# A change to a kernel

A Trainium2 kernel in Tile for eight cores. Each change is traced through the code before it is run; then its result is given, and at the end why.

## The inputs

From the reference program:

~~~python
D_MODEL = 1024
BATCH = 1
SEQ = 256
DEPTH = 2
CTX_LEN = 256
GRID_W = 64
POOL_GROUPS = 4
POOL_WINDOWS = (2, 4, 8, 16)
POOL_GROUP_DIM = 64
POOL_WIDTH = POOL_GROUPS * POOL_GROUP_DIM
NA_HEADS = 4
NA_HEAD_DIM = 64
NA_WIDTH = NA_HEADS * NA_HEAD_DIM
NA_WIN_ROWS = 8
NA_WIN_COLS = 16
NA_QCOLS = 16
NA_KCOLS = NA_QCOLS + NA_WIN_COLS
SGU_GROUPS = 4
SGU_GROUP_DIM = 64
SGU_WIDTH = SGU_GROUPS * SGU_GROUP_DIM
SGU_CHUNK = 128
MLA_HEADS = 4
MLA_Q_RANK = 256
MLA_KV_RANK = 128
MLA_NOPE_DIM = 64
MLA_ROPE_DIM = 32
MLA_V_DIM = 64
MLA_WIDTH = MLA_HEADS * MLA_V_DIM
MLA_SCALE = (MLA_NOPE_DIM + MLA_ROPE_DIM) ** -0.5
ROPE_BASE = 10000.0
ATTN_Q_BLOCK = 128
MIX_WIDTH = POOL_WIDTH + NA_WIDTH + SGU_WIDTH + MLA_WIDTH
IN_A = POOL_WIDTH
IN_B = 3 * NA_WIDTH
IN_C = 2 * SGU_WIDTH
IN_D = MLA_Q_RANK + MLA_KV_RANK + MLA_ROPE_DIM
OFF_B = IN_A
OFF_C = OFF_B + IN_B
OFF_D = OFF_C + IN_C
IN_WIDTH = OFF_D + IN_D
N_EXPERTS = 16
N_EXPERT_GROUPS = 4
TOP_K = 2
D_EXPERT = 256
~~~

The reference program's inputs, by name, type and shape, before any split over the cores:

~~~text
x: bfloat16 [1, 256, 1024]
c: bfloat16 [1, 1024]
ctx: bfloat16 [1, 256, 1024]
c_ctx: bfloat16 [1024]
ada_w: bfloat16 [2, 1024, 6144]
ada_b: bfloat16 [2, 6144]
norm1_g: bfloat16 [2, 1024]
norm2_g: bfloat16 [2, 1024]
w_in: bfloat16 [2, 1024, 1952]
w_out: bfloat16 [2, 1024, 1024]
pool_w: bfloat16 [2, 4, 64, 64]
pool_s: bfloat16 [2, 256]
na_rpb: bfloat16 [2, 4, 15, 31]
sgu_norm_g: bfloat16 [2, 256]
sgu_w: bfloat16 [2, 4, 128, 128]
sgu_b: bfloat16 [2, 4, 128]
mla_q_norm_g: bfloat16 [2, 256]
mla_w_uq: bfloat16 [2, 256, 384]
mla_kv_norm_g: bfloat16 [2, 128]
mla_w_ukv: bfloat16 [2, 128, 512]
router_w: bfloat16 [1024, 16]
router_b: bfloat16 [16]
moe_w_gate: bfloat16 [2, 16, 1024, 256]
moe_w_up: bfloat16 [2, 16, 1024, 256]
moe_w_down: bfloat16 [2, 16, 256, 1024]
final_g: bfloat16 [1024]
~~~

## The kernel

This version passes the check below. Parts that the changes do not touch are left out, as marked.

~~~python
import numpy as np
import ml_dtypes
import concourse.bass as bass
from concourse import mybir
BF = mybir.dt.bfloat16
HF = mybir.dt.float16
F32 = mybir.dt.float32
ACTF = mybir.ActivationFunctionType
ALU = mybir.AluOpType
AX = mybir.AxisListType
G8 = [list(range(8))]
EPS = 1e-6
# ... lines 13 to 66 left out
def kernel(tc, ins, outs):
# ... lines 68 to 74 left out
    cst_d = nc.inline_tensor(cst_np, name="cst_tab")
# ... lines 76 to 79 left out
    V, S, P, T, Y = nc.vector, nc.scalar, nc.gpsimd, nc.tensor, nc.sync
    def act(out, in_, func, **kw):
        return nc.scalar.activation(out=out, in_=in_, func=func, **kw)
    import contextlib
    with contextlib.ExitStack() as es:
        sb = es.enter_context(tc.sbuf_pool(name="sb", bufs=1))
        wk = es.enter_context(tc.sbuf_pool(name="wk", bufs=2))
        pb = es.enter_context(tc.psum_pool(name="pb", bufs=4))
        pz = es.enter_context(tc.psum_pool(name="pz", bufs=4))
        def t_(shape, dt, name, tag=None):
            return sb.tile(shape, dt, name=name, tag=tag) if tag else sb.tile(shape, dt, name=name)
# ... lines 91 to 95 left out
        def big(name):
            return pb.tile([128, 512], F32, name=name, tag="big")
        def small(name):
            return pz.tile([128, 512], F32, name=name, tag="small")
        def after(inst, prev):
# ... lines 101 to 138 stand in the diff
            wt = t_([128, 8, 192], BF, f"wt_{l}")
            W3.append(w3), WT.append(wt)
            for n, (dst, base) in enumerate(((w3[:, :, 0:64], 256), (w3[:, :, 64:128], 1024), (wt[:, :, 128:192], 1280), (wt[:, :, 0:64], 768), (wt[:, :, 64:128], 0))):
                if n == 1 and mid is not None:
                    mid()
                q = Y.dma_start(out=dst, in_=hd(l, base))
# ... lines 145 to 155 stand in the diff
        V.memset(eps[:], EPS)
        lnm = t_([128, 1], F32, "lnm")
        V.memset(lnm[:], -0.5 * float(np.log(96.0)))
        c40 = t_([128, 1], F32, "c40")
        V.memset(c40[:], 40.0)
        psc = pz.tile([128, 2], BF, name="psc", tag="small")
        T.transpose(psc[:], crow[:], idb[0:2, 0:2])
        cT = t_([128, 2], F32, "cT")
        V.tensor_copy(out=cT[:], in_=psc[:])
        ce = t_([128, 2], F32, "ce")
        V.tensor_scalar(out=ce[:], in0=cT[:], scalar1=-80.0, scalar2=None, op0=ALU.max)
        act(ce[:], ce[:], ACTF.Exp, scale=-1.0)
        V.tensor_scalar(out=ce[:], in0=ce[:], scalar1=1.0, scalar2=None, op0=ALU.add)
# ... lines 169 to 179 stand in the diff
        class Modulation:
            def __init__(self, l, c0, c1):
                self.l, self.c0, self.c1, self.n = l, c0, c1, c1 - c0
            def partial(self):
                l, c0, n = self.l, self.c0, self.n
                ps = small("psm")
                for o in range(n):
                    T.matmul(ps[:, 2 * o : 2 * o + 2], ada[l][:, 128 * (c0 + o) : 128 * (c0 + o) + 128], sc[:], start=True, stop=True)
                mine = w_([128, 96], F32, "mine")
                V.tensor_copy(out=mine[:, 0 : 2 * n], in_=ps[:, 0 : 2 * n])
                self.every = every = t_([128, 8, 96], F32, f"ev{l}{c0}", tag="ev")[:, :, 0 : 2 * n]
                with tc.collective(replica_groups=G8, shared_outs=[every], sems=1) as cc:
                    (recv,) = cc.sems
                    inc = cc.remote_dma_broadcast_einops(every, mine[:, 0 : 2 * n], remote_sem=recv, repeat="R p f -> S p R f")
                    cc.wait_inc(recv, inc, acquire=[every])
                    sent.append(cc.last_trigger)
# ... lines 196 to 212 left out
        def bc(ap, n=32):
            return ap.unsqueeze(2).to_broadcast([128, ap.shape[1], n])
        def inv_rms_a(x):
            sq = w_([128, 8, 32], BF, "sq")
            ms = small("ms")
            for hf in range(2):
                act(sq[:, 4 * hf : 4 * hf + 4], x[:, 4 * hf : 4 * hf + 4], ACTF.Square)
# ... lines 220 to 222 left out
        def inv_rms_b(ms):
            lr = w_([128, 32], F32, "lr")
            act(lr[:], ms[:, 0:32], ACTF.Ln, scale=1.0 / 1024, bias=eps[:])
            act(lr[:], lr[:], ACTF.Exp, scale=-0.5)
            return lr[:].unsqueeze(1).to_broadcast([128, 8, 32])
        class Norm:
            def __init__(self, x, a, b):
                self.x, self.a, self.b = x, a, b
            def stats(self):
                self.ms = inv_rms_a(self.x)
                self.t1 = w_([128, 8, 32], F32, "t1")
                V.tensor_tensor(out=self.t1[:], in0=self.x[:], in1=bc(self.a), op=ALU.mult)
                self.lrb = inv_rms_b(self.ms)
# ... lines 236 to 244 stand in the diff
                (recv,) = cc.sems
                inc = cc.remote_dma_broadcast_einops(every[:], hb[:], remote_sem=recv, repeat="R p k t -> S p k R t")
                cc.wait_inc(recv, inc, acquire=[every[:]])
                sent.append(cc.last_trigger)
            return every
        def a2a(out, in_, stream):
            with tc.collective(replica_groups=G8, shared_outs=[out], sems=1, stream=stream) as cc:
                (recv,) = cc.sems
                inc = cc.remote_dma_broadcast_einops(out, in_, remote_sem=recv, rearrange="R p S f -> S p R f")
                cc.wait_inc(recv, inc, acquire=[out])
                sent.append(cc.last_trigger)
        STR = ("lat", "ctx")
        xT = [t_([128, 8, 32], F32, f"xT{v}") for v in range(2)]
        XN, psx = [], []
        def plain(v):
            psx.append(pz.tile([128, 8, 32], BF, name=f"psx{v}", tag="small"))
# ... lines 261 to 280 stand in the diff
        Y.dma_start(out=ukv[:], in_=ins["mla_w_ukv"].rearrange("l p c -> p l c"))
        rope = t_([128, 384], F32, "rope")
        Y.dma_start(out=rope[64:128], in_=rkq_d[bass.ds(s, 1)].rearrange("a p f -> (a p) f"))
        ropek, ropeq = rope[:, 0:256], rope[:, 256:384]
        BA = []
        def load_bias(l):
            ba = t_([128, 2, 4, 64], BF, f"biasa{l}")
            rp = ins["na_rpb"]
            for qr in range(4):
                base = l * 465 + (7 - qr) * 31 + 15 - 63
                src = bass.AP(rp.tensor if hasattr(rp, "tensor") else rp, base, [[1, 64], [31, 4], [1, 64]])
                Y.dma_start(out=ba[64 * (qr % 2) : 64 * (qr % 2) + 64, qr // 2], in_=src)
# ... lines 293 to 300 stand in the diff
                paced(Y.dma_start(out=ada[l][:, c : c + 1024], in_=ins["ada_w"][l, :, c : c + 1024]))
        wo, wg, wu, wd = [], [], [], []
        def load_wo(l):
            o = t_([128, 4, 2, 1024], BF, f"wo{l}")
            src = ins["w_out"][l]
            for hh in range(2):
                for pair, off, base in ((0, 0, 256), (0, 64, 0), (1, 0, 768), (1, 64, 512)):
                    paced(Y.dma_start(out=o[off : off + 64, 2 * hh : 2 * hh + 2, pair, :], in_=src[base + 128 * hh : base + 128 * hh + 128].rearrange("(h p) n -> p h n", p=64)))
            wo.append(o)
        def moe_tiles(l):
            wg.append(t_([128, 2, 8, 256], BF, f"wg{l}", tag="wg"))
            wu.append(t_([128, 2, 8, 256], BF, f"wu{l}", tag="wu"))
            wd.append(t_([128, 2, 2, 1024], BF, f"wd{l}", tag="wd"))
        def load_up(l, e, gate=None):
            for t, nm in ((wg[l], "moe_w_gate"), (wu[l], "moe_w_up")):
                for kk in range(0, 8, 4):
                    q = Y.dma_start(out=t[:, e, kk : kk + 4], in_=ins[nm][l, e].rearrange("(k p) f -> p k f", p=128)[:, kk : kk + 4])
                    if gate is not None:
                        after(q, gate)
                        gate = None
                    paced(q)
# ... lines 322 to 330 left out
        Y.dma_start(out=ws0[:], in_=ins["sgu_w"].rearrange("l g p q -> p (l g) q"))
        smb = t_([4, 64], BF, "smb")
        Y.dma_start(out=smb[0:2], in_=ins["pool_s"][:, :])
        Y.dma_start(out=smb[2:4], in_=ins["sgu_norm_g"][:, :])
        band = t_([128, 2, 128], HF, "band")
        Y.dma_start(out=band[:], in_=band_d[bass.ds(pid, 1)].rearrange("a (k p) f -> p (a k) f", p=128))
        poolw = t_([64, 2, 64], BF, "poolw")
        Y.dma_start(out=poolw[:], in_=ins["pool_w"].rearrange("l g c d -> c (l g) d"))
        sgub = t_([128, 2, 128], BF, "sgub")
        Y.dma_start(out=sgub[64:128], in_=ins["sgu_b"].rearrange("l g q -> g l q").to_broadcast([64, 2, 128]))
# ... lines 341 to 344 left out
        Y.dma_start(out=rw0[:], in_=ins["router_w"].rearrange("(k p) e -> p k e", p=128))
        Y.dma_start(out=rb0[:], in_=ins["router_b"][:].unsqueeze(0).to_broadcast([64, 16]))
        moe_tiles(0)
        load_up(0, 0)
        mod_a.finish()
        pfill = small("fill")
        for _ in range(6):
# ... lines 352 to 360 stand in the diff
        rb = t_([64, 16], F32, "rb")
        def small_tables():
            pss_ = pz.tile([128, 4], BF, name="pssm", tag="small")
            T.transpose(pss_[64:128], smb[:], idb[0:4, 0:4])
            V.tensor_copy(out=sm[64:128], in_=pss_[64:128])
            pst = pz.tile([128, 256], BF, name="pst", tag="small")
            for l in range(2):
                T.transpose(pst[:, 128 * l : 128 * l + 128], ws0[:, l], idb)
            V.tensor_copy(out=wsT[:].rearrange("p l q -> p (l q)"), in_=pst[:])
        def make_bias(l):
            bo = t_([128, 256], BF, f"biaso{l}")
            pfl = pb.tile([128, 2, 4, 64], F32, name=f"pfl{l}", tag="big")
# ... lines 373 to 379 left out
        KEY = {}
        def keyset(l):
            KEY[l] = dict(
                kna=w_([64, 512], HF, "kna"), kml=w_([96, 512], HF, "kml"),
                vml=w_([128, 4, 64], HF, "vml"), tok=w_([128, 4, 128], HF, "tok"))
        QRY = {}
        class InProj:
# ... lines 387 to 390 left out
            def nat(self, k):
                return self.hl[:, k].rearrange("p r t -> p (r t)")
            def halve(self):
                self.hown = hown = w_([128, 8, 128], HF, "hown")
                V.tensor_copy(out=hown[:].rearrange("p k (r t) -> p k r t", t=16), in_=self.hl[:, :, :, bass.ds(s * 16, 16)])
            def ckv(self):
                l, v = self.l, self.v
                self.pa = pa = big("pa")
                for k in range(8):
                    T.matmul(pa[:, 0:256], W4[l][:, k, 256:384], self.nat(k), start=(k == 0), stop=(k == 7))
                self.sqk = w_([128, 256], BF, "sqk")
                act(self.sqk[:], pa[:, 0:256], ACTF.Square)
                self.ckg = w_([128, 256], HF, "ckg")
                if v == 0:
                    act(self.ckg[:], pa[:, 0:256], ACTF.Copy, scale=gqk[:, 4 + l : 5 + l])
                else:
                    V.tensor_scalar(out=self.ckg[:], in0=pa[:, 0:256], scalar1=gqk[:, 4 + l : 5 + l], scalar2=None, op0=ALU.mult)
            def cq(self):
                l = self.l
                hown = self.hown
                self.pc = pc = big("pc")
                for j in range(2):
                    for k in range(8):
                        T.matmul(pc[:, 128 * j : 128 * j + 128], W4[l][:, k, 128 * j : 128 * j + 128], hown[:, k, :], start=(k == 0), stop=(k == 7))
                self.sqq = w_([128, 256], BF, "sqq")
                act(self.sqq[:], pc[:, 0:256], ACTF.Square)
                self.cqg = w_([128, 2, 128], HF, "cqg")
# ... lines 418 to 434 stand in the diff
                T.matmul(pn[:, 0:256], ones[:], sqk[:], start=True, stop=True)
                for j in range(2):
                    T.matmul(pn[:, 256 + j : 257 + j], sqk[:, 128 * j : 128 * j + 128], ones[:, 0:1], start=True, stop=True)
                rk = w_([128, 258], F32, "rk")
                act(rk[:], pn[:, 0:258], ACTF.Ln, scale=1.0 / 128, bias=eps[:])
                act(rk[:], rk[:], ACTF.Exp, scale=-0.5)
                pu = small("pu")
                T.matmul(pu[0:64, 0:256], ukv[:, l, 0:64], ckg[:], start=True, stop=True)
                for j in range(2):
                    T.matmul(pu[:, 256 + 64 * j : 320 + 64 * j], ckg[:, 128 * j : 128 * j + 128], ukv[:, l, 64:128], start=True, stop=True)
# ... lines 445 to 451 stand in the diff
                act(self.qna[:], pc[0:64, 256:384], ACTF.Copy, scale=0.125)
            def q_ml(self):
                l, v, sqq, cqg = self.l, self.v, self.sqq, self.cqg
                pq = small("pq")
                for j in range(2):
                    T.matmul(pq[:, 0:128], ones[:], sqq[:, 128 * j : 128 * j + 128], start=(j == 0), stop=(j == 1))
                for j in range(2):
                    T.matmul(pq[:, 128:256], uq[:, 2 * l + j, :], cqg[:, j], start=(j == 0), stop=(j == 1))
                rq = w_([128, 128], F32, "rq")
                act(rq[:], pq[:, 0:128], ACTF.Ln, scale=1.0 / 256, bias=eps[:])
                act(rq[:], rq[:], ACTF.Exp, scale=-0.5, bias=lnm[:])
                self.qml = qml = w_([96, 128], HF, "qml")
                if v == 0:
                    V.tensor_tensor(out=qml[0:64], in0=pq[0:64, 128:256], in1=rq[0:64], op=ALU.mult)
                    rtq = w_([128, 128], F32, "rtq")
                    V.tensor_tensor(out=rtq[64:128], in0=rq[64:128], in1=ropeq[64:128], op=ALU.mult)
# ... lines 468 to 473 left out
            def sgu(self):
                l, pc, hown = self.l, self.pc, self.hown
                for k in range(8):
                    T.matmul(pc[:, 384:448], hown[:, k, :], WT[l][:, k, 128:192], start=(k == 0), stop=(k == 7))
                xs = t_([128, 192], F32, f"gx{l}{self.v}", tag=f"gx")
                V.tensor_scalar(out=xs[:], in0=pc[:, 256:448], scalar1=-7.5, scalar2=None, op0=ALU.max)
                self.xs = xs
            def gelu(self, step):
# ... lines 482 to 502 left out
            def tok(self, pool):
                l, v, K = self.l, self.v, self.K
                pk = small("pk")
                n = 128 if pool else 64
                for j in range(2):
                    for k in range(8):
                        T.matmul(pk[:, 128 * j : 128 * j + n], self.nat(k)[:, 128 * j : 128 * j + 128], WT[l][:, k, 0:n], start=(k == 0), stop=(k == 7))
                act(K["tok"][:, 2 * v : 2 * v + 2, 0:n], pk[:, 0:256].rearrange("p (j c) -> p j c", j=2)[:, :, 0:n], ACTF.Copy)
        def st(ap):
            return ap.rearrange("p (r t) -> p r t", t=16)
        class Attend:
# ... lines 514 to 516 left out
            def scores(self, ps):
# ... lines 518 to 525 left out
                nm, rs = w4_([128, 1], F32, "nm"), w4_([128, 1], F32, "rs")
# ... lines 527 to 530 left out
            def diag(self):
                rs = self.rs
                V.reciprocal(out=rs[:], in_=rs[:])
                self.dg = w4_([128, 128], HF, "dg")
                V.tensor_scalar(out=self.dg[:], in0=idb, scalar1=rs[:], scalar2=None, op0=ALU.mult)
            def turn(self):
                n = self.n
                pt = big("psT")
                for j in range(n // 128):
                    T.matmul(pt[:, 128 * j : 128 * j + 128], self.pr[:, 128 * j : 128 * j + 128], self.dg[:], start=True, stop=True)
                self.pts = pts = w_([128, 512], HF, "pts")
                half = n // 2
                act(pts[:, 0:half], pt[:, 0:half], ACTF.Copy)
                V.tensor_copy(out=pts[:, half:n], in_=pt[:, half:n])
            def values(self, dst):
                po = small("po")
                nt = self.n // 128
                for j in range(nt):
                    T.matmul(po[0:64, 0:128], self.vt[:, (self.c0 // 128) + j, 0:64], self.pts[:, 128 * j : 128 * j + 128], start=(j == 0), stop=(j == nt - 1))
                V.tensor_copy(out=dst, in_=st(po[0:64, 0:128]))
        BIAS = {}
        class Mix:
            def __init__(self, l, v, I):
                self.l, self.v, self.I = l, v, I
                K = KEY[l]
# ... lines 556 to 558 left out
            def dst(self, pair, off):
                return self.ml[off : off + 64, :, pair, :]
            def pool(self):
                l, v, K = self.l, self.v, KEY[self.l]
                self.pd = pd = small("pd")
                for hf in range(2):
                    T.matmul(pd[0:64, 0:128], K["tok"][:, 2 * v + hf, 64:128], band[:, hf, :], start=(hf == 0), stop=(hf == 1))
                self.dT = w_([64, 128], HF, "dT")
                act(self.dT[:], pd[0:64, 0:128], ACTF.Copy)
            def pool2(self):
                l, pd = self.l, self.pd
                T.matmul(pd[64:128, 128:256], poolw[:, l], self.dT[:], start=True, stop=True)
                V.tensor_scalar(out=self.dst(0, 64), in0=st(pd[64:128, 128:256]), scalar1=sm[64:128, l : l + 1], scalar2=None, op0=ALU.mult)
            def gating(self):
                l = self.l
                pm = small("pm")
                T.matmul(pm[64:128, 0:128], self.I.vg[:], wsT[:, l], start=True, stop=True)
                mx = w_([128, 128], F32, "mx")
                V.scalar_tensor_tensor(out=mx[64:128], in0=pm[64:128, 0:128], scalar=sm[64:128, 2 + l : 3 + l], in1=sgub[64:128, l], op0=ALU.mult, op1=ALU.add)
                V.tensor_tensor(out=self.dst(1, 64), in0=st(mx[64:128]), in1=st(self.I.ge[64:128, 0:128]), op=ALU.mult)
# ... lines 579 to 582 left out
        def gated_add(x, ps, gate):
            tg = w_([128, 4, 32], F32, "tg")
            V.tensor_tensor(out=tg[:], in0=ps.rearrange("p (m t) -> p m t", t=32), in1=bc(gate), op=ALU.mult)
            V.tensor_tensor(out=x, in0=x, in1=tg[:], op=ALU.add)
# ... lines 587 to 593 stand in the diff
                for hf in range(2):
                    pw = small(f"pwo{hf}")
                    for m in range(4 * hf, 4 * hf + 4):
                        i = 0
                        for hh in range(4):
                            for pair in range(2):
                                T.matmul(pw[:, 32 * (m % 4) : 32 * (m % 4) + 32], wo[l][:, hh, pair, 128 * m : 128 * m + 128], mrv[:, hh, pair], start=(i == 0), stop=(i == 7))
# ... lines 601 to 613 stand in the diff
                for k in range(8):
                    T.matmul(pl[0:32, 0:16], self.h2f[:, k, :], rw[:, k, :], start=(k == 0), stop=(k == 7))
                V.tensor_scalar(out=dst, in0=pl[0:32, 0:16], scalar1=-87.0, scalar2=None, op0=ALU.max)
        def route(scr, n):
            def g_(shape, name):
                return w_([64] + shape, F32, name)[0:n]
            act(scr, scr, ACTF.Exp, scale=-1.0)
            V.tensor_scalar(out=scr, in0=scr, scalar1=1.0, scalar2=None, op0=ALU.add)
            V.reciprocal(out=scr, in_=scr)
            bs = g_([4, 2, 2], "bs")
            V.tensor_tensor(out=bs.rearrange("p g a b -> p (g a b)"), in0=scr, in1=rb[0:n], op=ALU.add)
# ... lines 625 to 627 left out
            t1, t2, t3 = g_([4], "tt1"), g_([4], "tt2"), g_([4], "tt3")
# ... lines 629 to 644 left out
            dgt = t_([64, 16, 32], HF, f"dgt{n}", tag="dgt")
            for v in range(n // 32):
                r = slice(32 * v, 32 * v + 32)
                V.tensor_tensor(out=dgt[r], in0=self_[r].unsqueeze(2).to_broadcast([32, 16, 32]),
                                in1=idb[r, r].unsqueeze(1).to_broadcast([32, 16, 32]), op=ALU.mult)
            return dgt
        def route_send(dgt, nv):
            gsnd = t_([128, 8, 2, 64], HF, f"gsnd{nv}", tag="gsnd")
            for v in range(nv):
                r = slice(32 * v, 32 * v + 32)
                pg = small("pgb")
                T.matmul(pg[:], ones[r, :], dgt[r].rearrange("p e t -> p (e t)"), start=True, stop=True)
                act(gsnd[:, :, v], pg[:].rearrange("p (r f) -> p r f", r=8), ACTF.Copy)
            grc = t_([128, 8, 2, 64], HF, f"grc{nv}", tag="grc")
            f = 64 * nv
            if nv == 2:
                a2a(grc[:].rearrange("p r v f -> p r (v f)"), gsnd[:].rearrange("p r v f -> p r (v f)"), None)
            else:
                a2a(grc[:, :, 0], gsnd[:, :, 0], None)
            return [grc[:, :, v] for v in range(nv)]
# ... lines 665 to 673 stand in the diff
            def gate(self):
                self.G = self.mm(wg[self.l], "pg")
            def silu(self):
                se = w_([128, 512], F32, "sil")
                act(se[:], self.G[:], ACTF.Relu, bias=c40[:])
                act(se[:], se[:], ACTF.Exp, scale=-1.0, bias=c40[:])
# ... lines 680 to 695 stand in the diff
                for half in range(2):
                    for mp in range(2):
                        py2 = big("py2")
                        for mi in range(2):
                            m = 4 * half + 2 * mp + mi
                            for j in range(4):
                                T.matmul(py2[:, 256 * mi : 256 * mi + 256], wd[l][:, j // 2, j % 2, 128 * m : 128 * m + 128], hid[:, j, :], start=(j == 0), stop=(j == 3))
                        dsty = ys[half][:, :, 2 * mp : 2 * mp + 2, :].rearrange("p r m t -> p m r t")
                        srcy = py2[:].rearrange("p (m r t) -> p m r t", m=2, t=32)
                        if mp == 0:
                            act(dsty, srcy, ACTF.Copy)
                        else:
# ... lines 708 to 713 stand in the diff
            for half in range(2):
                pys = small("pys")
                for r in range(8):
                    T.matmul(pys[:, 0:128], idb, yr[half][:, r, :], start=(r == 0), stop=(r == 7))
                k = slice(4 * half, 4 * half + 4)
                gated_add(xT[v][:, k], pys[:, 0:128], gate[:, k])
        def modulated(v):
            hl = t_([128, 8, 8, 32], HF, f"h1_0{v}", tag=f"h1{v}")
            for k in range(8):
                d = hl[:, k].rearrange("p r t -> p (r t)")
                x_ = XN[v][:, k].rearrange("p r t -> p (r t)")
                if k in (1, 4, 6):
                    act(d, x_, ACTF.Identity, scale=A1[0][:, k, v : v + 1], bias=MOD[0][:, k, v : v + 1])
                else:
                    V.tensor_scalar(out=d, in0=x_, scalar1=A1[0][:, k, v : v + 1], scalar2=MOD[0][:, k, v : v + 1], op0=ALU.mult, op1=ALU.add)
            return hl
        def hid_(l, v):
            return w_([128, 4, 256], BF, "hid")
        keyset(0)
# ... lines 733 to 806 stand in the diff
        m1.gating()
        m1.na.values(m1.dst(0, 0))
        mr1 = m1.send()
# ... lines 810 to 903 stand in the diff
        hal0 = o0.send()
# ... lines 905 to 922 stand in the diff
        resid(1, 0, yr0)
        x = xT[0]
        sq = w_([128, 8, 32], BF, "sq")
        tf = w_([128, 8, 32], HF, "tf")
        for hf in range(2):
            k = slice(4 * hf, 4 * hf + 4)
            act(sq[:, k], x[:, k], ACTF.Square)
            V.tensor_tensor(out=tf[:, k], in0=x[:, k], in1=bc(vec[:, 128 + 4 * hf : 132 + 4 * hf]), op=ALU.mult)
        ms = small("msf")
        po = [big("pof") for _ in range(2)]
        for k in range(8):
            T.matmul(ms[0:32, 0:1], sq[:, k, :], ones[:, 0:1], start=(k == 0), stop=(k == 7))
        for k in range(8):
            T.matmul(po[k // 4][0:32, 128 * (k % 4) : 128 * (k % 4) + 128], tf[:, k, :], idb, start=True, stop=True)
        fr = w_([32, 1], F32, "fr")
        act(fr[:], ms[0:32, 0:1], ACTF.Ln, scale=1.0 / 1024, bias=eps[0:32])
        act(fr[:], fr[:], ACTF.Exp, scale=-0.5)
        fin = t_([64, 1024], BF, "fin", tag="xrow")[0:32]
        act(fin[:, 0:512], po[0][0:32], ACTF.Copy, scale=fr[:])
        V.tensor_scalar(out=fin[:, 512:1024], in0=po[1][0:32], scalar1=fr[:], scalar2=None, op0=ALU.mult)
        fall = [t_([128, (12, 8)[i], 512], BF, f"fall{i}", tag=("ada", "wd")[i])[0:32, 0:8] for i in range(2)]
        with tc.collective(replica_groups=G8, shared_outs=fall, sems=2, stream="lat") as cc:
            for i in range(2):
                inc = cc.remote_dma_broadcast_einops(fall[i], fin[:, 512 * i : 512 * i + 512], remote_sem=cc.sems[i], repeat="R p f -> S p R f")
# ... lines 947 to 950 left out
~~~

## The check

Each version is built for the chip and then run in the instruction-level simulator with its race detector on. The run must end, and the outputs must be finite and agree with the reference within bounds. A version can fail by a data race, a semaphore race, a deadlock, NaN or inf, wrong values, a read of memory that it has not written, or a refusal by the build. The simulator fills memory that was never written with NaN and refuses most reads of bytes that still belong to an earlier tile. Tile gives a tile its slot at its first write; tiles of one tag take their slots in the order in which the code first writes them, while other ready work may be reordered; a deadlock over slots is found when the kernel is built.

## Change 1, to the kernel above

~~~diff
--- before.py
+++ after.py
@@ -101,38 +101,39 @@
             tc.add_manual_dep(inst.ins, prev.ins.name, mybir.DependencyInfo(mybir.DependencyClass.Sync, mybir.DependencyReason.DATA), reason="load pacing")
         es.enter_context(tc.manual_schedule(engines={mybir.EngineType.PE, mybir.EngineType.DVE, mybir.EngineType.Activation, mybir.EngineType.SP}))
         crow = t_([2, 128], BF, "crow")
+        cst = t_([128, 512], BF, "cst")
+        xrow = t_([64, 1024], BF, "xrow", tag="xrow")
+        ada = [t_([128, 6144], BF, "ada0", tag="ada")]
+        vr1 = t_([96, 128], BF, "vr1")
+        vr2 = t_([40, 128], BF, "vr2")
+        g_r = t_([6, 128], BF, "g_r")
         S.dma_start(out=crow[0:1], in_=ins["c"][:, :])
         Y.dma_start(out=crow[1:2], in_=ins["c_ctx"][:].unsqueeze(0))
-        cst = t_([128, 512], BF, "cst")
-        Y.dma_start(out=cst[:, 0:128], in_=cst_d[:, 0:128])
+        S.dma_start(out=cst[:, 0:128], in_=cst_d[:, 0:128])
         idb, flip, mask = cst[:, 0:128], cst[:, 128:256], cst[:, 256:512]
-        xrow = t_([64, 1024], BF, "xrow", tag="xrow")
-        for i, nm in enumerate(("x", "ctx")):
+        def load_rows(i, nm):
             Y.dma_start(
                 out=xrow[32 * i : 32 * i + 32],
                 in_=ins[nm][0].rearrange("(s r t) d -> s r t d", s=2, r=8)[:, bass.ds(pid, 1)].rearrange("s r t d -> (s r) t d"),
             )
-        ada = [t_([128, 6144], BF, "ada0", tag="ada")]
+        load_rows(0, "x")
         Y.dma_start(out=ada[0][:, 0:2048], in_=ins["ada_w"][0, :, 0:2048])
-        vr1 = t_([96, 128], BF, "vr1")
+        load_rows(1, "ctx")
         S.dma_start(out=vr1[:], in_=ins["ada_b"].rearrange("l (m p) -> (l m) p", p=128))
-        vr2 = t_([40, 128], BF, "vr2")
-        S.dma_start(out=vr2[0:16], in_=ins["norm1_g"].rearrange("l (m p) -> (l m) p", p=128))
-        S.dma_start(out=vr2[16:32], in_=ins["norm2_g"].rearrange("l (m p) -> (l m) p", p=128))
-        S.dma_start(out=vr2[32:40], in_=ins["final_g"].rearrange("(m p) -> m p", p=128))
-        g_r = t_([6, 128], BF, "g_r")
-        S.dma_start(out=g_r[0:4], in_=ins["mla_q_norm_g"].rearrange("l (j p) -> (l j) p", p=128))
-        S.dma_start(out=g_r[4:6], in_=ins["mla_kv_norm_g"][:, :])
         W4, W1, W3, WT = [], [], [], []
         def hd(l, base):
             w = ins["w_in"][l].rearrange("(k p) c -> p k c", p=128)
             return w[:, :, base : base + 256].rearrange("p k (g c) -> p k g c", g=4)[:, :, bass.ds(h, 1), :].rearrange("p k g c -> p k (g c)")
-        def load_win_a(l):
+        def load_win_a(l, mid=None):
             w = ins["w_in"][l].rearrange("(k p) c -> p k c", p=128)
             w4 = t_([128, 8, 416], BF, f"w4_{l}")
             w1 = t_([128, 8, 128], BF, f"w1_{l}")
             W4.append(w4), W1.append(w1)
-            r = [Y.dma_start(out=w4[:, 4 * i : 4 * i + 4], in_=w[:, 4 * i : 4 * i + 4, 1536:1952]) for i in range(2)]
+            r = []
+            for i in range(2):
+                r.append(Y.dma_start(out=w4[:, 4 * i : 4 * i + 4], in_=w[:, 4 * i : 4 * i + 4, 1536:1952]))
+                if i == 0 and mid is not None:
+                    mid()
             return r + [Y.dma_start(out=w1[:, :, 0:64], in_=hd(l, 512))]
         def load_win_b(l, mid=None):
             w3 = t_([128, 8, 128], BF, f"w3_{l}")
@@ -145,11 +146,17 @@
                 if l:
                     paced(q)
         def rope_cols(l):
-            V.tensor_copy(out=W1[l][:, :, 64:96], in_=W4[l][:, :, 384:416])
+            P.tensor_copy(out=W1[l][:, :, 64:96], in_=W4[l][:, :, 384:416])
             for j in range(4):
-                V.tensor_copy(out=W1[l][:, :, 96 + 8 * j : 104 + 8 * j], in_=W4[l][:, :, 384 + 8 * (j ^ 1) : 392 + 8 * (j ^ 1)])
+                P.tensor_copy(out=W1[l][:, :, 96 + 8 * j : 104 + 8 * j], in_=W4[l][:, :, 384 + 8 * (j ^ 1) : 392 + 8 * (j ^ 1)])
         sent = []
-        win_a = load_win_a(0)
+        def vectors():
+            Y.dma_start(out=vr2[0:16], in_=ins["norm1_g"].rearrange("l (m p) -> (l m) p", p=128))
+            Y.dma_start(out=vr2[16:32], in_=ins["norm2_g"].rearrange("l (m p) -> (l m) p", p=128))
+            Y.dma_start(out=vr2[32:40], in_=ins["final_g"].rearrange("(m p) -> m p", p=128))
+            Y.dma_start(out=g_r[0:4], in_=ins["mla_q_norm_g"].rearrange("l (j p) -> (l j) p", p=128))
+            Y.dma_start(out=g_r[4:6], in_=ins["mla_kv_norm_g"][:, :])
+        win_a = load_win_a(0, vectors)
         ones = t_([128, 128], BF, "ones")
         V.memset(ones[:], 1.0)
         eps = t_([128, 1], F32, "eps")
@@ -169,11 +176,7 @@
         V.reciprocal(out=ce[:], in_=ce[:])
         sc = t_([128, 2], HF, "sc")
         V.tensor_tensor(out=sc[:], in0=cT[:], in1=ce[:], op=ALU.mult)
-        psv = pz.tile([128, 96 + 40], BF, name="psv", tag="small")
-        T.transpose(psv[:, 0:96], vr1[:], idb[0:96, 0:96])
-        T.transpose(psv[:, 96:136], vr2[:], idb[0:40, 0:40])
         vec = t_([128, 136], F32, "vec")
-        V.tensor_copy(out=vec[:], in_=psv[:])
         MOD = [t_([128, 48, 2], F32, f"mod{l}") for l in range(2)]
         A1 = [t_([128, 8, 2], F32, f"a1_{l}") for l in range(2)]
         A2 = [t_([128, 8, 2], F32, f"a2_{l}") for l in range(2)]
@@ -236,9 +239,10 @@
             def apply(self, out_h, out_f=None):
                 t1 = self.t1
                 V.tensor_tensor(out=t1[:], in0=t1[:], in1=self.lrb, op=ALU.mult)
-                V.tensor_tensor(out=out_h[:], in0=t1[:], in1=bc(self.b), op=ALU.add)
+                ready = V.tensor_tensor(out=out_h[:], in0=t1[:], in1=bc(self.b), op=ALU.add)
                 if out_f is not None:
                     V.tensor_tensor(out=out_f[:], in0=t1[:], in1=bc(self.b), op=ALU.add)
+                return ready
         def gather_h(hb, name, tag, stream):
             every = t_([128, 8, 8, 32], HF, "hall" + name, tag=tag)
             with tc.collective(replica_groups=G8, shared_outs=[every[:]], sems=1, stream=stream) as cc:
@@ -261,20 +265,24 @@
             for k in range(8):
                 T.transpose(psx[v][:, k, :], xrow[32 * v : 32 * v + 32, 128 * k : 128 * k + 128], idb[32 * v : 32 * v + 32, 32 * v : 32 * v + 32])
             lrb = inv_rms_b(inv_rms_a(psx[v]))
+            act(xT[v][:], psx[v][:], ACTF.Copy)
             xb = w_([128, 8, 32], HF, "hb")
-            V.tensor_tensor(out=xb[:], in0=psx[v][:], in1=lrb, op=ALU.mult)
+            ready.append(V.tensor_tensor(out=xb[:], in0=psx[v][:], in1=lrb, op=ALU.mult))
             XN.append(gather_h(xb, f"x{v}", f"hg{v}", STR[v]))
+        ready = []
         plain(0)
         mod_a.partial()
         plain(1)
+        psv = pz.tile([128, 96 + 40], BF, name="psv", tag="small")
+        T.transpose(psv[:, 0:96], vr1[:], idb[0:96, 0:96])
+        T.transpose(psv[:, 96:136], vr2[:], idb[0:40, 0:40])
+        V.tensor_copy(out=vec[:], in_=psv[:])
         psmb = pz.tile([128, 6], BF, name="psgb", tag="small")
         T.transpose(psmb[:], g_r[:], idb[0:6, 0:6])
-        for v in range(2):
-            V.tensor_copy(out=xT[v][:], in_=psx[v][:])
         gqk = t_([128, 6], F32, "gqk")
         V.tensor_copy(out=gqk[:], in_=psmb[:])
-        after(win_a[1], sent[0])
-        after(win_a[2], sent[2])
+        after(win_a[1], ready[0])
+        after(win_a[2], ready[1])
         u0 = t_([128, 4, 96], BF, "uq0")
         Y.dma_start(out=u0[:], in_=ins["mla_w_uq"].rearrange("l (j p) c -> p (l j) c", p=128))
         ukv = t_([128, 2, 128], BF, "ukv")
@@ -293,8 +301,8 @@
             BA.append(ba)
         bulk = []
         def paced(inst):
-            if len(bulk) >= 3:
-                after(inst, bulk[-3])
+            if len(bulk) >= 4:
+                after(inst, bulk[-4])
             bulk.append(inst)
         def load_ada(l, c0, c1):
             for c in range(c0, c1, 1024):
@@ -352,9 +360,9 @@
             T.matmul(pfill[:], ones[:], ada[0][:, 0:512], start=True, stop=True)
         uq = t_([128, 4, 128], BF, "uq")
         def query_tables():
-            V.tensor_copy(out=uq[:, :, 0:96], in_=u0[:])
+            P.tensor_copy(out=uq[:, :, 0:96], in_=u0[:])
             for b in range(4):
-                V.tensor_copy(out=uq[:, :, 96 + 8 * b : 104 + 8 * b], in_=u0[:, :, 64 + 8 * (b ^ 1) : 72 + 8 * (b ^ 1)])
+                P.tensor_copy(out=uq[:, :, 96 + 8 * b : 104 + 8 * b], in_=u0[:, :, 64 + 8 * (b ^ 1) : 72 + 8 * (b ^ 1)])
         sm = t_([128, 4], F32, "sm")
         wsT = t_([128, 2, 128], BF, "wsT")
         rw = t_([128, 8, 16], F32, "rw")
@@ -418,17 +426,18 @@
                 for j in range(2):
                     V.tensor_scalar(out=self.cqg[:, j], in0=pc[:, 128 * j : 128 * j + 128], scalar1=gqk[:, 2 * l + j : 2 * l + j + 1], scalar2=None, op0=ALU.mult)
             def keys_na(self):
-                l, v, K, c, pa = self.l, self.v, self.K, self.c, self.pa
+                l, v, K, c = self.l, self.v, self.K, self.c
+                pa_ = big("pb_")
                 for k in range(8):
-                    T.matmul(pa[:, 256:512], W1[l][:, k, :], self.nat(k), start=(k == 0), stop=(k == 7))
-                act(K["kna"][:, c], pa[0:64, 256:512], ACTF.Copy)
+                    T.matmul(pa_[:, 256:512], W1[l][:, k, :], self.nat(k), start=(k == 0), stop=(k == 7))
+                act(K["kna"][:, c], pa_[0:64, 256:512], ACTF.Copy)
                 if v == 0:
                     r1, r2 = (w_([128, 256], F32, "se") for i in range(2))
-                    V.tensor_tensor(out=r1[64:96], in0=pa[64:96, 256:512], in1=ropek[64:96], op=ALU.mult)
-                    V.tensor_tensor(out=r2[64:96], in0=pa[96:128, 256:512], in1=ropek[96:128], op=ALU.mult)
+                    V.tensor_tensor(out=r1[64:96], in0=pa_[64:96, 256:512], in1=ropek[64:96], op=ALU.mult)
+                    V.tensor_tensor(out=r2[64:96], in0=pa_[96:128, 256:512], in1=ropek[96:128], op=ALU.mult)
                     P.tensor_tensor(out=K["kml"][64:96, c], in0=r1[64:96], in1=r2[64:96], op=ALU.add)
                 else:
-                    V.tensor_copy(out=K["kml"][64:96, c], in_=pa[64:96, 256:512])
+                    V.tensor_copy(out=K["kml"][64:96, c], in_=pa_[64:96, 256:512])
             def keys_ml(self):
                 l, v, K, c, sqk, ckg = self.l, self.v, self.K, self.c, self.sqk, self.ckg
                 pn = small("pn")
@@ -445,7 +454,8 @@
                 V.tensor_tensor(out=K["kml"][0:64, c], in0=pu[0:64, 0:256], in1=rk[0:64, 0:256], op=ALU.mult)
                 V.tensor_tensor(out=K["vml"][:, 2 * v : 2 * v + 2], in0=pu[:, 256:384].rearrange("p (j c) -> p j c", j=2), in1=rk[:, 256:258].unsqueeze(2).to_broadcast([128, 2, 64]), op=ALU.mult)
             def q_na(self):
-                l, pc, hown = self.l, self.pc, self.hown
+                l, hown = self.l, self.hown
+                self.pc = pc = big("pd_")
                 for k in range(8):
                     T.matmul(pc[:, 256:384], W3[l][:, k, :], hown[:, k, :], start=(k == 0), stop=(k == 7))
                 self.qna = w_([64, 128], HF, "qna")
@@ -587,7 +597,7 @@
         class Owner:
             def __init__(self, l, v, mr):
                 self.l, self.v, self.mr = l, v, mr
-            def project(self):
+            def project(self, mid=None):
                 l, v = self.l, self.v
                 mrv = self.mr[:].rearrange("p (s h) a t -> p h a s t", s=2)
                 gate = modv(l, 2, v)
@@ -601,13 +611,15 @@
                                 i += 1
                     k = slice(4 * hf, 4 * hf + 4)
                     gated_add(xT[v][:, k], pw[:, 0:128], gate[:, k])
+                if mid is not None:
+                    mid()
                 self.norm = Norm(xT[v], A2[l][:, :, v], modv(l, 3, v))
                 self.norm.stats()
             def send(self):
                 v = self.v
                 h2b = w_([128, 8, 32], HF, "h2b")
                 self.h2f = w_([128, 8, 32], F32, "h2f")
-                self.norm.apply(h2b, self.h2f)
+                self.ready = self.norm.apply(h2b, self.h2f)
                 return gather_h(h2b, f"2{self.l}{v}", f"hg{v}", STR[v])
             def logits(self, dst):
                 pl = small("plg")
@@ -665,9 +677,9 @@
         class Up:
             def __init__(self, l, hal2, e, hid):
                 self.l, self.h, self.e, self.hid = l, hal2, e, hid
-            def mm(self, w, name):
-                ps = big(name)
-                for f in range(2):
+            def mm(self, w, name, ps=None, fs=range(2)):
+                ps = big(name) if ps is None else ps
+                for f in fs:
                     for k in range(8):
                         T.matmul(ps[:, 256 * f : 256 * f + 256], w[:, self.e, k, 128 * f : 128 * f + 128], self.h[:, k].rearrange("p r t -> p (r t)"), start=(k == 0), stop=(k == 7))
                 return ps
@@ -680,16 +692,17 @@
                 act(se[:], se[:], ACTF.Ln, bias=1.0)
                 self.sg = w_([128, 512], BF, "sg")
                 act(self.sg[:], se[:], ACTF.Exp, scale=-1.0)
-            def up(self):
-                self.U = self.mm(wu[self.l], "pu_")
+            def up(self, fs=range(2)):
+                self.U = self.mm(wu[self.l], "pu_", None if 0 in fs else self.U, fs)
             def mul(self):
                 V.tensor_tensor(out=self.sg[:], in0=self.G[:], in1=self.sg[:], op=ALU.mult)
-                V.tensor_tensor(out=self.sg[:], in0=self.U[:], in1=self.sg[:], op=ALU.mult)
+                e = self.e
+                V.tensor_tensor(out=self.hid[:, 2 * e : 2 * e + 2, :].rearrange("p f t -> p (f t)"), in0=self.U[:], in1=self.sg[:], op=ALU.mult)
             def weigh(self, grc):
                 e = self.e
-                V.tensor_tensor(out=self.hid[:, 2 * e : 2 * e + 2, :].rearrange("p f (r t) -> p f r t", t=32), in0=self.sg[:].rearrange("p (f r t) -> p f r t", f=2, t=32),
-                                in1=grc[:, :, 32 * e : 32 * e + 32].unsqueeze(1).to_broadcast([128, 2, 8, 32]), op=ALU.mult)
-        def moe_down(l, v, hid):
+                q = self.hid[:, 2 * e : 2 * e + 2, :].rearrange("p f (r t) -> p f r t", t=32)
+                V.tensor_tensor(out=q, in0=q, in1=grc[:, :, 32 * e : 32 * e + 32].unsqueeze(1).to_broadcast([128, 2, 8, 32]), op=ALU.mult)
+        def moe_down(l, v, hid, mid=None):
             ys = [t_([128, 8, 4, 32], BF, f"ys{i}_{l}{v}", tag=f"ys{i}") for i in range(2)]
             yr = [t_([128, 8, 128], BF, f"yr{i}_{l}{v}", tag=f"yr{i}") for i in range(2)]
             with tc.collective(replica_groups=G8, shared_outs=[yr[0][:], yr[1][:]], sems=2, stream=STR[v]) as cc:
@@ -708,6 +721,8 @@
                             V.tensor_copy(out=dsty, in_=srcy)
                     inc = cc.remote_dma_broadcast_einops(yr[half][:], ys[half][:].rearrange("p r m t -> p r (m t)"), remote_sem=cc.sems[half], rearrange="R p S f -> S p R f")
                     cc.wait_inc(cc.sems[half], inc, acquire=[yr[half][:]])
+                    if half == 0 and mid is not None:
+                        mid()
             return yr
         def resid(l, v, yr):
             gate = modv(l, 5, v)
@@ -733,74 +748,72 @@
         i0 = InProj(0, 0, modulated(0))
         i0.ckv()
         i0.halve()
+        rope_cols(0)
+        query_tables()
         i0.cq()
-        rope_cols(0)
         i1 = InProj(0, 1, modulated(1))
         i0.keys_na()
-        query_tables()
+        i1.ckv()
         i0.keys_ml()
         i0.q_ml()
-        i1.ckv()
         i1.keys_na()
         i0.q_na()
+        i1.keys_ml()
         BIAS[0] = make_bias(0)
         m0 = Mix(0, 0, i0)
         m0.na.scores(big("psS")[:])
-        i1.keys_ml()
+        i0.sgu()
         m0.mla.scores(big("psS")[:])
-        i0.sgu()
+        i0.tok(True)
+        m0.na.diag()
         i0.gelu(0)
         i0.gelu(1)
-        m0.na.diag()
+        i1.tok(True)
+        m0.na.turn()
         m0.mla.diag()
-        i0.tok(True)
-        i1.tok(True)
+        m0.mla.turn()
+        small_tables()
+        m0.pool()
         i0.gelu(2)
         i0.gelu(3)
-        small_tables()
-        m0.na.turn()
-        m0.pool()
-        m0.mla.turn()
+        m0.na.values(m0.dst(0, 0))
         i0.gelu(4)
-        m0.na.values(m0.dst(0, 0))
+        mod_b = Modulation(0, 16, 48)
+        mod_b.partial()
+        m0.mla.values(m0.dst(1, 0))
         m0.pool2()
         m0.gating()
-        m0.mla.values(m0.dst(1, 0))
         mr0 = m0.send()
         i1.halve()
         i1.cq()
-        mod_b = Modulation(0, 16, 48)
-        mod_b.partial()
         i1.q_ml()
-        i1.q_na()
         mod_b.finish()
         o0 = Owner(0, 0, mr0)
-        o0.project()
+        o0.project(i1.q_na)
         hal0 = o0.send()
-        load_up(0, 1, sent[-1])
+        load_up(0, 1, o0.ready)
         load_down(0)
         m1 = Mix(0, 1, i1)
-        psc_ = big("psS")
-        m1.mla.scores(psc_[:, 0:256])
-        m1.na.scores(psc_[:, 256:512])
+        m1.mla.scores(big("psS")[:, 0:256])
+        m1.na.scores(big("psS")[:, 0:256])
         i1.sgu()
         i1.gelu(0)
+        i1.gelu(1)
+        m1.mla.diag()
+        m1.na.diag()
         V.tensor_copy(out=rw[:], in_=rw0[:])
         V.tensor_copy(out=rb[:], in_=rb0[:])
         scr = w_([64, 16], F32, "scr")
-        i1.gelu(1)
-        m1.mla.diag()
-        m1.na.diag()
         i1.gelu(2)
         i1.gelu(3)
         i1.gelu(4)
+        m1.mla.turn()
+        m1.na.turn()
+        m1.pool()
         o0.logits(scr[0:32])
         hid0, hid1 = hid_(0, 0), hid_(0, 1)
         u0_ = Up(0, hal0, 0, hid0)
         u1_ = Up(0, hal0, 1, hid0)
-        m1.mla.turn()
-        m1.na.turn()
-        m1.pool()
         u0_.gate()
         m1.mla.values(m1.dst(1, 0))
         m1.pool2()
@@ -810,94 +823,93 @@
         u0_.silu()
         u0_.up()
         u1_.gate()
+        u0_.mul()
         o1 = Owner(0, 1, mr1)
-        o1.project()
+        o1.project(lambda: u1_.up((0,)))
         hal1 = o1.send()
+        u1_.up((1,))
+        u1_.silu()
         ada.append(t_([128, 6144], BF, "ada1", tag="ada"))
         load_ada(1, 0, 6144)
-        after(bulk[-6], sent[-1])
+        after(bulk[-6], o1.ready)
         load_bias(1)
         for i in load_win_a(1):
             paced(i)
         load_win_b(1)
         load_wo(1)
-        u0_.mul()
-        u1_.silu()
-        u1_.up()
         o1.logits(scr[32:64])
         dgt = route(scr[:], 64)
         u1_.mul()
         v0_ = Up(0, hal1, 0, hid1)
         v1_ = Up(0, hal1, 1, hid1)
         v0_.gate()
-        gr = route_send(dgt, 2)
         v0_.silu()
         v0_.up()
-        u0_.weigh(gr[0])
-        u1_.weigh(gr[0])
-        yr0 = moe_down(0, 0, hid0)
+        gr = route_send(dgt, 2)
         v0_.mul()
-        v0_.weigh(gr[1])
         mod_c = Modulation(1, 0, 48)
         mod_c.partial()
         v1_.gate()
         v1_.silu()
         v1_.up()
         BIAS[1] = make_bias(1)
+        u0_.weigh(gr[0])
+        u1_.weigh(gr[0])
+        yr0 = moe_down(0, 0, hid0)
+        v1_.mul()
+        v0_.weigh(gr[1])
+        v1_.weigh(gr[1])
         rope_cols(1)
         keyset(1)
         mod_c.finish()
-        v1_.mul()
-        v1_.weigh(gr[1])
-        resid(0, 0, yr0)
-        yr1 = moe_down(0, 1, hid1)
+        yr1 = moe_down(0, 1, hid1, lambda: resid(0, 0, yr0))
         n0 = Norm(xT[0], A1[1][:, :, 0], modv(1, 0, 0))
         n0.stats()
         hb = w_([128, 8, 32], HF, "hb")
         n0.apply(hb)
         H0 = gather_h(hb, "10", "h10", "lat")
-        i0 = InProj(1, 0, H0)
-        i0.ckv()
-        i0.halve()
-        i0.cq()
         resid(0, 1, yr1)
         n1 = Norm(xT[1], A1[1][:, :, 1], modv(1, 0, 1))
         n1.stats()
         hb = w_([128, 8, 32], HF, "hb")
-        n1.apply(hb)
+        ready.append(n1.apply(hb))
         H1 = gather_h(hb, "11", "h11", "ctx")
         moe_tiles(1)
-        load_up(1, 0, sent[-1])
+        load_up(1, 0, ready[-1])
         load_up(1, 1)
         load_down(1)
+        i0 = InProj(1, 0, H0)
+        i1 = InProj(1, 1, H1)
+        i0.ckv()
+        i0.halve()
+        i0.cq()
         i0.keys_na()
         i0.keys_ml()
         i0.q_ml()
         i0.q_na()
+        i1.ckv()
+        i1.keys_na()
+        i1.keys_ml()
+        m0 = Mix(1, 0, i0)
+        m0.na.scores(big("psS")[:])
         i0.sgu()
+        m0.mla.scores(big("psS")[:])
+        i0.tok(True)
+        m0.na.diag()
         i0.gelu(0)
-        i0.tok(True)
         i0.gelu(1)
+        i1.tok(False)
+        m0.na.turn()
+        m0.mla.diag()
+        m0.mla.turn()
+        m0.pool()
         i0.gelu(2)
         i0.gelu(3)
+        m0.na.values(m0.dst(0, 0))
         i0.gelu(4)
-        m0 = Mix(1, 0, i0)
-        i1 = InProj(1, 1, H1)
-        i1.ckv()
-        i1.keys_na()
-        m0.na.scores(big("psS")[:])
-        i1.keys_ml()
-        m0.mla.scores(big("psS")[:])
-        i1.tok(False)
-        m0.na.diag()
-        m0.pool()
+        m0.mla.values(m0.dst(1, 0))
+        m0.pool2()
         m0.gating()
-        m0.na.turn()
-        m0.mla.diag()
-        m0.pool2()
-        m0.mla.turn()
-        m0.na.values(m0.dst(0, 0))
-        m0.mla.values(m0.dst(1, 0))
         mr0 = m0.send()
         o0 = Owner(1, 0, mr0)
         o0.project()
@@ -905,18 +917,18 @@
         scr = w_([64, 16], F32, "scr")
         o0.logits(scr[0:32])
         dgt = route(scr[0:32], 32)
-        gr = route_send(dgt, 1)
         hid0 = hid_(1, 0)
         u0_ = Up(1, hal0, 0, hid0)
         u1_ = Up(1, hal0, 1, hid0)
         u0_.gate()
         u0_.silu()
         u0_.up()
+        gr = route_send(dgt, 1)
+        u0_.mul()
         u1_.gate()
-        u0_.mul()
         u1_.silu()
+        u1_.up()
         u0_.weigh(gr[0])
-        u1_.up()
         u1_.mul()
         u1_.weigh(gr[0])
         yr0 = moe_down(1, 0, hid0)
~~~

### Trace

1. The diff in order.
   - Start: `cst`, `xrow`, `ada`, `vr1`, `vr2` and `g_r` are declared earlier; `cst` and `vr1` load on the Activation queue; `vectors` runs inside `load_win_a` between the two `w4` halves.
   - `rope_cols` and `query_tables` move to GpSimd.
   - `psv`/`vec` move behind `plain(1)`; `xT` is copied by ScalarE inside `plain`.
   - Pacing gates become DVE instructions (`ready`); pacing depth goes from 3 to 4.
   - `keys_na` takes its own big bank `pb_`; `q_na` takes `pd_`.
   - `project` and `moe_down` gain `mid`; `Up.up` can be split; `mul` writes `hid` and `weigh` works in place.
   - The main sequences of both layers are reordered.

2. Start gates. `after(win_a[1], ready[0])` holds the SP queue, which runs in code order, at the second `w4` half. What does `ready[0]` need? It is the DVE multiply of `plain(0)`: rows 0..31 of `xrow` (`load_rows(0, "x")`, earlier on SP), `idb` (Activation queue), and earlier DVE work fed by `crow`. None of that lies behind `win_a[1]`. `ready[1]` also follows the copy of `mine` on DVE, which needs `ada[0][:, 0:2048]`, and `load_rows(1, "ctx")`; both precede `win_a` on SP. The list `r` still holds w4a, w4b, w1, so the indices match. No cycle.

3. `vec`. Its transposes read `vr1` (96 rows) and `vr2` (16+16+8 = 40 rows). All the DMAs are issued, the SP ones before `win_a[1]`. Among printed lines the first reads through `vec` come late; `finish` is left out, but `mod_a.finish()` is called after `V.tensor_copy(out=vec[:], in_=psv[:])`. `partial` uses only `ada` and `sc`. `gqk` is still written before `ckv`.

4. `plain`: ScalarE and DVE both read `psx[v]` in one bank. The Trainium skill says two engines reading one bank and quadrant collide; Tile orders a same-bank pair of engines within a tensor, so the two reads are serialised. Small slots: psc, psx0, ms, psm, psx1, ms, psv, psgb. `psx0` now dies inside `plain(0)`, so the live count falls.

5. GpSimd operands. `W1`, `W4`, `uq` and `u0` are SBUF bf16, each partition copying to itself, so the rule that GpSimd cannot touch PSUM is kept. `rope_cols(0)` comes before `i0.keys_na()` and `query_tables()` before `i0.q_ml()`, so written bytes exist under those names. `rope_cols(1)` follows `load_win_a(1)`.

6. `q_na` and `sgu`. Does `xs` read `pc[:, 256:448]` from a bank only partly written? `q_na` sets `self.pc = pd_` and writes 256:384; `sgu` writes 384:448 into the same tile; 192 columns in all. `q_na` precedes `sgu` for layer-0 i0, for layer-0 i1 (through `o0.project(i1.q_na)`) and for layer-1 i0. `sgu`'s start flag clears bits, not data, and the first group is finished. `cqg` and `sqq` were taken from the other tile inside `cq`. `Mix(0, 1, i1)` is built after `o0.project`, so `qna` exists.

7. Keys and values. `m0.na.scores` uses 512 columns of `kna`: both `keys_na` come first. `mla.scores` needs `kml`; both `keys_ml` precede it. `na.values` reads four `tok` blocks, and `i0.tok` and `i1.tok` precede it in both layers; in layer 1 `i1.tok(False)` writes columns 0:64, all that `values` reads. `small_tables()` precedes `pool2` and `gating`. `pts` has two live tiles for two slots.

8. Big slots (4). Layer 0 to the scores: `pd_`, `pfl`, `psS`, `psS`, with `pd_` ended by `sgu`. Then m0's two `psT`, i1's `pc` and `pd_`, two `psS`, two `psT`. Then G0, U0, G1 (3 live); `u0_.mul` frees two before `u1_.up((0,))`. G1, U1 end at `u1_.mul`, before `v0_.gate`. At `moe_down(0, 0)` G and U of `v1_` are live, since `v1_.mul()` comes afterwards; two slots remain for four `py2`. Would a strict rotation stick? The passing code kept `pc` across two later `psS`, with its reader `sgu` behind them, so slots come from a free pool. Two free slots suffice, each `py2` being drained at once.

9. Split `up`. `fs=(0,)` gives `None`, so a new bank; `fs=(1,)` passes `self.U`. f=0 finishes k=0..7 before f=1's start flag, so no partial sum is lost. `u1_` reads `wu[0][:, 1]`, gated on `o0.ready`, which precedes it on DVE and depends on none of those loads.

10. `mul`/`weigh`. U (PSUM) times `sg` (SBUF) goes to `hid[:, 2e:2e+2]`, 512 elements, bf16 as before; then an elementwise in-place multiply at identical addresses. Each `weigh` follows its `mul`: u0, u1, v0, v1, and layer 1's pair. `moe_down` follows both weighs. At most one PSUM input each, which is legal.

11. `yr1 = moe_down(0, 1, hid1, lambda: resid(0, 0, yr0))`. Tags `yr0`/`yr1` have one slot each. The collective names the new `yr` in `shared_outs`, and half 0 is sent before `mid` reads the old one. Does that lock? The new tile's first write must wait for the `resid` matmuls. Those stand on PE behind half 0's `py2` matmuls, which need `hid1`, `wd` and a big slot; draining `py2` needs ACT, DVE and `ys`, whose old tiles are released by the earlier sends. None of this needs the new `yr`. `resid` needs old data that peers sent in `moe_down(0, 0)`, a small bank and DVE. So the remote send waits while PE goes on, and then gets its slot. It locks only if the collective puts the blocked instruction on PE, ACT or DVE; the printed lines do not show its engine. Across cores the same holds, as no peer's old send depends on the new one.

12. Remaining gates. `after(bulk[-6], o1.ready)`: six chunks of 1024, so the first one. `ready[-1]` is `n1.apply`'s result. `mod_b.partial` moves up; `ev` was read out in `mod_a.finish()`, and `mod_b.finish()` precedes `modv(0, 2, ·)` in `o0.project`. `gx` is free, as `i0.gelu(4)` precedes `i1.sgu`. Layer 1's `dgt` precedes `route_send`.

13. Weighing. No unwritten read, illegal operand or certain cycle was found. The riskiest new access is the late read of the old `yr0` inside the second `moe_down`; it is closed by `mid()` standing on PE behind only the `py2` matmuls, which do not need the new tile. A build deadlock there is the residual risk. The forecast is a pass.

Verdict before the run: it passes the check (chance of passing: 68 in 100).

### Result

The version passed the check.

## Why change 1 passed

A near version deadlocked:

~~~text
concourse.bass_interp.DeadlockException: Deadlock detected!
Tile yr0_01_1420 (needed by I-1422, InstRemoteDMABroadcastHostgenTriggerAnt from kernel.py::707) is waiting for a slot of tag 'yr0' of pool 'sb' (bufs=1); all of that tag's slots are held by yr0_00_1352.
Tile yr1_01_1421 (needed by I-1422, InstRemoteDMABroadcastHostgenTriggerAnt from kernel.py::707) is waiting for a slot of tag 'yr1' of pool 'sb' (bufs=1); all of that tag's slots are held by yr1_00_1353.
Tile sg_1214 (needed by I-1215, InstActivation from kernel.py::82) is waiting for a slot of tag 'sg' (without tag= or offset=, a tile's tag is its name) of pool 'wk' (bufs=2); all of that tag's slots are held by sg_1116, sg_958.
[cut]
~~~

From that version to this one:

~~~diff
--- before.py
+++ after.py
@@ -697,10 +697,11 @@
             def mul(self):
                 V.tensor_tensor(out=self.sg[:], in0=self.G[:], in1=self.sg[:], op=ALU.mult)
-                V.tensor_tensor(out=self.sg[:], in0=self.U[:], in1=self.sg[:], op=ALU.mult)
+                e = self.e
+                V.tensor_tensor(out=self.hid[:, 2 * e : 2 * e + 2, :].rearrange("p f t -> p (f t)"), in0=self.U[:], in1=self.sg[:], op=ALU.mult)
             def weigh(self, grc):
                 e = self.e
-                V.tensor_tensor(out=self.hid[:, 2 * e : 2 * e + 2, :].rearrange("p f (r t) -> p f r t", t=32), in0=self.sg[:].rearrange("p (f r t) -> p f r t", f=2, t=32),
-                                in1=grc[:, :, 32 * e : 32 * e + 32].unsqueeze(1).to_broadcast([128, 2, 8, 32]), op=ALU.mult)
-        def moe_down(l, v, hid):
+                q = self.hid[:, 2 * e : 2 * e + 2, :].rearrange("p f (r t) -> p f r t", t=32)
+                V.tensor_tensor(out=q, in0=q, in1=grc[:, :, 32 * e : 32 * e + 32].unsqueeze(1).to_broadcast([128, 2, 8, 32]), op=ALU.mult)
+        def moe_down(l, v, hid, mid=None):
             ys = [t_([128, 8, 4, 32], BF, f"ys{i}_{l}{v}", tag=f"ys{i}") for i in range(2)]
             yr = [t_([128, 8, 128], BF, f"yr{i}_{l}{v}", tag=f"yr{i}") for i in range(2)]
@@ -721,4 +722,6 @@
                     inc = cc.remote_dma_broadcast_einops(yr[half][:], ys[half][:].rearrange("p r m t -> p r (m t)"), remote_sem=cc.sems[half], rearrange="R p S f -> S p R f")
                     cc.wait_inc(cc.sems[half], inc, acquire=[yr[half][:]])
+                    if half == 0 and mid is not None:
+                        mid()
             return yr
         def resid(l, v, yr):
@@ -860,6 +863,5 @@
         keyset(1)
         mod_c.finish()
-        yr1 = moe_down(0, 1, hid1)
-        resid(0, 0, yr0)
+        yr1 = moe_down(0, 1, hid1, lambda: resid(0, 0, yr0))
         n0 = Norm(xT[0], A1[1][:, :, 0], modv(1, 0, 0))
         n0.stats()
~~~

The place that could most easily lock is the two-slot tag `sg`. `silu` fills it in the order u0_, u1_, v0_, v1_. The change puts `gr = route_send(dgt, 2)` after `v0_.silu()`. In code order on ScalarE, v0_'s `sg` write now stands before the `gsnd` copies that produce `gr`.

In the near version `mul` left its product in `sg`, and only `weigh(gr[0])` read it out. v0_'s `sg` needs a slot from `u0_.weigh`. That needs `gr`, and `gr` needs ScalarE copies behind the blocked activation. The message fits: `sg_1214` waits while `sg_1116` and `sg_958` hold both slots; by the order in which `silu` fills the tag, these are v0_, u1_ and u0_.

Here `mul` writes its result to `hid`, so u0_'s and u1_'s slots are free after `u0_.mul()` and `u1_.mul()`, both before `v0_.silu()` and free of `gr`. `weigh` then works in `hid`. In the kernel before change 1, `route_send` preceded `v0_.silu()`, which protected the old `weigh`.

The `yr0`/`yr1` lines are likely a consequence, since `resid` lies behind the stuck work. The cut message does not show whether moving `resid` was needed alone; that is not run. The deciding rule, slots held until the last reader on in-order engines, comes from the message and code.

On a chip. No chip run of this version is shown, and a pass in the simulator leaves that open.

The trace in hindsight. The pass was foreseen without its main reason: no step examined the slots of `sg`. Step 10 recorded that the product goes to `hid`, but checked only legality and order, not the slots freed.

Step 11's "half 0 is sent before `mid` reads the old one" holds only for the order of the code and is false of the run: with one slot per `yr` tag, that send must wait for `resid`'s reads. The step then says so itself. Its doubt about the engine of the blocked instruction was left open; `cc.wait_inc` is not that instruction, since it merely declares a count and holds no engine, and the pass settles that no lock arises there.

Step 13 accordingly ranks the `yr` access as riskiest, while `sg`, which locked the near version, was not weighed. Step 12's claims on `ev` and `gx` rest on left-out `finish` and `gelu` lines. The recounts in steps 6, 8 and 12 hold.

To carry over. When a change moves a producer such as `route_send` behind a write to a small slot tag on the same in-order engine, check that the tag's earlier tiles are released without needing that producer's result.
